# A change to a kernel

A Trainium2 kernel in Tile. Each change is traced through the code before it is run; then its result is given, and at the end why.

## The inputs

From the reference program:

~~~python
D_MODEL = 1024
BATCH = 1
SEQ = 1024
DEPTH = 1
HEAD_DIM = 64
D_MIX = 2 * D_MODEL
A_HEADS = D_MIX // 4 // HEAD_DIM
A_WIDTH = A_HEADS * HEAD_DIM
A_PATTERNS = ((128, 1), (512, 4), (2048, 16))
B_WIDTH = D_MIX // 2
B_HEADS = B_WIDTH // HEAD_DIM
B_GROUPS = 2
B_STATE = 128
B_CONV = 4
B_CHUNK = 128
C_HEADS = D_MIX // 4 // HEAD_DIM
C_KV_HEADS = 2
C_REP = C_HEADS // C_KV_HEADS
C_WIDTH = C_HEADS * HEAD_DIM
C_KV_WIDTH = C_KV_HEADS * HEAD_DIM
C_WINDOW = 128
BAND_BLOCK = 128
NORM_EPS = 1e-6
A_COLS = 4 * A_WIDTH
B_CONV_CH = B_WIDTH + 2 * B_GROUPS * B_STATE
B_COLS = B_WIDTH + B_CONV_CH + B_HEADS
C_COLS = 2 * C_WIDTH + 2 * C_KV_WIDTH
IN_COLS = A_COLS + B_COLS + C_COLS
kernel_name = "hymba_dilated_ssd_sinkswa_trunk"
_drawn_inputs = setup_inputs
def setup_inputs(seed: int = 0) -> dict:
    key = jax.random.key(seed)
    ks = jax.random.split(key, 16)
    f32 = jnp.float32
    x = jax.random.normal(ks[0], (BATCH, SEQ, D_MODEL), f32)
    c = jax.random.normal(ks[1], (BATCH, D_MODEL), f32)
    ada_w = jax.random.normal(ks[2], (DEPTH, D_MODEL, 3 * D_MODEL), f32) * (0.5 * D_MODEL ** -0.5)
    ada_b = jax.random.normal(ks[3], (DEPTH, 3 * D_MODEL), f32) * 0.02
    pre_norm_w = 1.0 + 0.02 * jax.random.normal(ks[4], (DEPTH, D_MODEL), f32)
    post_norm_w = 1.0 + 0.02 * jax.random.normal(ks[5], (DEPTH, D_MODEL), f32)
    w_in = jax.random.normal(ks[6], (DEPTH, D_MODEL, IN_COLS), f32) * D_MODEL ** -0.5
    conv_w = jax.random.normal(ks[7], (DEPTH, B_CONV, B_CONV_CH), f32) * B_CONV ** -0.5
    conv_b = 0.02 * jax.random.normal(ks[8], (DEPTH, B_CONV_CH), f32)
    dt0 = jnp.exp(jax.random.uniform(ks[9], (DEPTH, B_HEADS), f32,
                                     math.log(1e-3), math.log(1e-1)))
    dt_bias = dt0 + jnp.log(-jnp.expm1(-dt0))
    a_log = jnp.log(jax.random.uniform(ks[10], (DEPTH, B_HEADS), f32, 1.0, 16.0))
    d_skip = 1.0 + 0.02 * jax.random.normal(ks[11], (DEPTH, B_HEADS), f32)
    ssm_norm_w = 1.0 + 0.02 * jax.random.normal(ks[12], (DEPTH, B_WIDTH), f32)
    sinks = 0.5 * jax.random.normal(ks[13], (DEPTH, C_HEADS), f32)
    w_out = jax.random.normal(ks[14], (DEPTH, D_MIX, D_MODEL), f32) * D_MIX ** -0.5
    return {"x": x, "c": c, "ada_w": ada_w, "ada_b": ada_b, "pre_norm_w": pre_norm_w,
            "post_norm_w": post_norm_w, "w_in": w_in, "conv_w": conv_w, "conv_b": conv_b,
            "dt_bias": dt_bias, "a_log": a_log, "d_skip": d_skip, "ssm_norm_w": ssm_norm_w,
            "sinks": sinks, "w_out": w_out}
def setup_inputs(seed=0):
    import zlib
    import numpy as np
    out = dict(_drawn_inputs(seed))
    spreads = {}
    factors = {'pre_norm_w': 6.903,
     'post_norm_w': 22.452,
     'conv_b': 64.0,
     'd_skip': 200.0,
     'ssm_norm_w': 200.0,
     'sinks': 200.0}
    for name, (base, spread) in spreads.items():
        noise = np.random.default_rng([zlib.crc32(name.encode()), seed]).standard_normal(out[name].shape)
        drawn = base * np.exp(spread * noise) if base else spread * noise
        out[name] = __import__('jax').numpy.asarray(drawn.astype(out[name].dtype))
    for name, factor in factors.items():
        out[name] = (out[name] * factor).astype(out[name].dtype)
    return out
~~~

## The kernel

This version passes the check below. Parts that the changes do not touch are left out, as marked.

~~~python
import math
from contextlib import ExitStack
import numpy as np
import concourse.bass as bass
import concourse.tile as tile
from concourse import bacc, bass_isa, mybir
from concourse.bass_utils import run_bass_kernel_spmd
from concourse.masks import make_identity
from concourse._compat import with_exitstack
F32 = mybir.dt.float32
F32R = mybir.dt.float32r
AF = mybir.ActivationFunctionType
ALU = mybir.AluOpType
PSUM = bass.MemoryType.PSUM
DRAM = bass.MemoryType.DRAM
P = 128
SEQ = 1024
DM = 1024
NT = SEQ // P
KT = DM // P
IN_COLS = 5904
QA, KA, VA, ZA = 0, 512, 1024, 1536
ZB, XS, BB, CB, DT = 2048, 3072, 4096, 4352, 4608
QC, ZC, KC, VC = 4624, 5136, 5648, 5776
NEG = -1.0e30
EPS = 1e-6
VW = 640
N_RELU = 8
# ... lines 29 to 33 left out
    def band(key, query):
        d = query[None, :] - key[:, None]
        return np.where((d >= 0) & (d <= 128), 0.0, NEG)
# ... lines 37 to 39 left out
    mult = ((d >= 0) & (d <= 128)).astype(np.int64) + ((d >= 0) & (d <= 512) & (d % 4 == 0))
# ... lines 41 to 44 left out
MASK_W = 512 + 1024
def fap(ap, off, dims):
    return bass.AP(tensor=ap.tensor, offset=ap.offset + off, ap=[list(ap.ap[0])] + [list(d) for d in dims])
def f32(ap):
    return ap.bitcast(F32)
@with_exitstack
def trunk_kernel(ctx: ExitStack, tc, x, c, ada_w, ada_b, pre_w, post_w, w_in, conv_w, conv_b,
# ... lines 52 to 54 left out
    const = ctx.enter_context(tc.tile_pool(name="const", bufs=1))
    dram = ctx.enter_context(tc.tile_pool(name="dram", bufs=1, space=DRAM))
    pp = ctx.enter_context(tc.tile_pool(name="pp", bufs=2, space=PSUM))
    pq_cm = tc.tile_pool(name="pq", bufs=2, space=PSUM)
    pq = pq_cm.__enter__()
    pa_cm = tc.tile_pool(name="pa", bufs=2, space=PSUM)
    pa = pa_cm.__enter__()
    def bank(tag="s"):
        if tag in ("pp", "pq"):
            t = (pp if tag == "pp" else pq).tile([P, 512], F32, tag=tag, name="pp")
        else:
            t = pa.tile([P, 512], F32, tag=tag, name="pa_" + tag)
        return t
    ident = const.tile([P, P], F32, name="ident")
    make_identity(nc, ident)
    ones = const.tile([P, P], F32, name="ones")
    dve.memset(ones, 1.0)
    mhalf = const.tile([P, 1], F32, name="mhalf")
    dve.memset(mhalf, -0.5)
    tri = const.tile([P, P], F32, name="tri")
    y_dram = [dram.tile([P, SEQ], F32, name=f"y_dram{i}") for i in range(16)]
    z_dram = [dram.tile([P, SEQ], F32, name=f"z_dram{i}") for i in range(8)]
    v_dram = dram.tile([SEQ, VW], F32, name="v_dram")
    l_dram = [dram.tile([4, SEQ], F32, name=f"l_dram{i}") for i in range(8)]
    m_dram = [dram.tile([2, SEQ], F32, name=f"m_dram{i}") for i in range(4)]
    r_dram = [dram.tile([2, SEQ], F32, name=f"r_dram{i}") for i in range(8)]
    ss_dram = [dram.tile([1, SEQ], F32, name=f"ss_dram{i}") for i in range(2)]
    rs_dram = [dram.tile([1, SEQ], F32, name=f"rs_dram{i}") for i in range(2)]
    at_dram = dram.tile([P, P], F32, name="at_dram")
    hpool_cm = tc.tile_pool(name="hpool", bufs=1)
    hpool = hpool_cm.__enter__()
    h_hi = [hpool.tile([P, SEQ], F32R, name=f"h_hi{i}") for i in range(KT)]
    h_lo = [hpool.tile([P, SEQ], F32R, name=f"h_lo{i}") for i in range(KT)]
    wpool_cm = tc.tile_pool(name="wpool", bufs=2)
    wpool = wpool_cm.__enter__()
    w_in_v = w_in[0].rearrange("(kt p) n -> p kt n", p=P)
    pin = tc.keep_in_program_order
    def load_raw(col0):
        raw = wpool.tile([P, KT, P], F32, tag="w_raw", name="w_raw")
        if isinstance(col0, tuple):
            for i, c0 in enumerate(col0):
                nc.sync.dma_start(raw[:, :, 64 * i:64 * i + 64], w_in_v[:, :, c0:c0 + 64])
        else:
            nc.sync.dma_start(raw, w_in_v[:, :, col0:col0 + P])
        return raw
    def split_w(raw, eng=None):
        hi = wpool.tile([P, KT, P], F32R, tag="w_hi", name="w_hi", bufs=3)
        lo = wpool.tile([P, KT, P], F32R, tag="w_lo", name="w_lo", bufs=3)
        i = act.copy(hi, raw), (eng or dve).tensor_tensor(lo, raw, f32(hi), op=ALU.subtract)
        return hi, lo, i
    def proj_step(ps, hi, lo, kt, halves=(0, 1), pinned=False):
        for i, (w, h) in enumerate(((hi, h_hi), (lo, h_hi), (hi, h_lo))):
            for b in halves:
                ins = pe.matmul(ps[b], w[:, kt, :], h[kt][:, b * 512:(b + 1) * 512],
                                start=(kt == 0 and i == 0), stop=(kt == KT - 1 and i == 2))
                if pinned:
                    pin(ins)
    ready = {}
    def prefetch(col0):
        if col0 is not None:
            ready[col0] = split_w(load_raw(col0))[:2]
    def proj_t(col0):
        if col0 not in ready:
            prefetch(col0)
        hi, lo = ready.pop(col0)
        ps = [bank("pp"), bank("pq")]
        for kt in range(KT):
            proj_step(ps, hi, lo, kt)
        return ps
    def proj_n(pieces, n, evac, slots=None):
        tiles = []
        for k0 in range(0, KT, 3):
            nk = min(3, KT - k0)
            raw = wpool.tile([P, 3, 328], F32, tag="w_raw", name="wn_raw")
# ... lines 129 to 133 left out
            hi = p_hi.tile([P, 3, 328], F32R, tag=t_hi, name="wn_hi", bufs=b_hi)
            act.copy(hi[:, :nk], raw[:, :nk])
            lo = p_lo.tile([P, 3, 328], F32R, tag=t_lo, name="wn_lo", bufs=b_lo)
# ... lines 137 to 148 left out
    def row_bcast(ap, n):
        return bass.AP(tensor=ap.tensor, offset=ap.offset, ap=[[0, P], [1, n]])
    st_cm = tc.tile_pool(name="startup", bufs=1)
    st = st_cm.__enter__()
    row_c = st.tile([8, P], F32, name="row_c")
    rows1 = st.tile([32, P], F32, name="rows1")
# ... lines 155 to 159 left out
    HALF = (slice(0, 512), slice(512, 1024))
    def chunk(name, tag):
        return st.tile([P, DM], F32, tag="rows_" + tag, name=name, bufs=4)
    x_rows, scales, shifts = [], [], []
    def load_x(half):
        for tt in range(4 * half, 4 * half + 4):
            x_rows.append(chunk("x_sb", "ac"[half]))
            nc.sync.dma_start(x_rows[tt], x_v[:, tt, :])
    def load_scale(half):
        scales.append([])
        for k in range(0, KT, 2):
            t = chunk("scale_w", "bd"[half]).rearrange("p (k n) -> p k n", k=2)
            nc.sync.dma_start(t, ada_v[:, k:k + 2, DM + 512 * half:DM + 512 * half + 512])
            scales[half] += [t[:, 0], t[:, 1]]
    first_cols = (BB, CB, XS)
    load_x(0)
    load_scale(0)
    first_raw = [load_raw(first_cols[n]) for n in range(2)] + [st.tile([P, KT, P], F32, name="w_raw3")]
    nc.sync.dma_start(first_raw[2], w_in_v[:, :, first_cols[2]:first_cols[2] + P])
    load_scale(1)
    load_x(1)
    for k in range(KT):
        shifts.append(chunk("shift_w", "ed"[k // 4]))
        nc.sync.dma_start(shifts[k], ada_v[:, k, 0:DM])
    rows2 = st.tile([68, P], F32, name="rows2")
    dsk = const.tile([8, 2], F32, name="dsk")
    dtb = const.tile([P, 16], F32, name="dtb")
    aneg = const.tile([P, 16], F32, name="aneg")
    sink_b = const.tile([P, 8], F32, name="sink_b")
    nc.sync.dma_start(rows2[0:48, :], conv_w[0].rearrange("k (t p) -> (k t) p", p=P))
    nc.sync.dma_start(rows2[48:60, :], conv_b.rearrange("o (t p) -> (o t) p", p=P))
    nc.sync.dma_start(rows2[60:68, :], ssm_w.rearrange("o (t p) -> (o t) p", p=P))
    nc.sync.dma_start(dsk, d_skip.rearrange("o (t h) -> (o t) h", h=2))
    raw3 = load_raw(XS + P)
    nc.sync.dma_start(tri, consts[:, MASK_W:])
# ... lines 195 to 197 left out
    ssq = st.tile([P, NT], F32, name="ssq")
    rstd = st.tile([P, NT], F32, name="rstd")
    def square(tt):
        sq_junk = st.tile([P, DM], F32, tag="sq_junk", name="sq_junk")
        pin(act.activation(sq_junk, x_rows[tt], AF.Square, scale=1.0 / math.sqrt(DM), accum_out=ssq[:, tt:tt + 1]))
        pin(pool.tensor_scalar(rstd[:, tt:tt + 1], ssq[:, tt:tt + 1], EPS, None, op0=ALU.add))
        pin(pool.tensor_tensor(rstd[:, tt:tt + 1], rstd[:, tt:tt + 1], mhalf, op=ALU.pow))
    def normalise(tt):
        pin(dve.tensor_scalar(x_rows[tt], x_rows[tt], rstd[:, tt:tt + 1], None, op0=ALU.mult))
    turned = {}
    def turn(half, j, tag):
        ps = turned[half, j] = bank(tag)
        for i in range(4):
            pin(pe.transpose(ps[:, i * P:(i + 1) * P], x_rows[4 * half + i][:, j * P:(j + 1) * P], ident))
    def scaled_hi(half, j):
        pin(act.activation(h_hi[j][:, HALF[half]], turned[half, j], AF.Identity, scale=sc[:, j:j + 1]))
    def scaled_lo(half, j):
        pin(dve.scalar_tensor_tensor(h_lo[j][:, HALF[half]], turned[half, j], sc[:, j:j + 1],
                                     f32(h_hi[j][:, HALF[half]]), op0=ALU.mult, op1=ALU.subtract))
    h_f = {}
    def exact(half, j):
        if j not in h_f:
            h_f[j] = chunk("h_f", "ba"[j // 4])
        pin(pool.tensor_tensor(h_f[j][:, HALF[half]], f32(h_hi[j][:, HALF[half]]), f32(h_lo[j][:, HALF[half]]),
                               op=ALU.add))
    def shifted_hi(j):
        pin(act.activation(h_hi[j], h_f[j], AF.Identity, bias=sh[:, j:j + 1]))
    def shifted_lo(j):
        pin(dve.scalar_tensor_tensor(h_lo[j], h_f[j], sh[:, j:j + 1], f32(h_hi[j]), op0=ALU.add, op1=ALU.subtract))
    c_one = st.tile([P, KT, 32], F32, name="c_one")
    acc = st.tile([P, 512], F32, name="mod_acc")
    ones2 = const.tile([P, 2], F32, name="ones2")
    sc = st.tile([P, KT], F32, name="sc")
    sh = st.tile([P, KT], F32, name="sh")
    def scale_products(half, ps, ks):
        for k in ks:
            pin(pe.matmul(ps[32 * (k % 4):32 * (k % 4) + 32], c_one[:, k, :], scales[half][k], start=(k < 4),
                          stop=(k >= 4), skip_group_check=True))
    def scale_sums(half):
        ps = bank()
        for i in range(4):
            pin(pe.matmul(ps[:, i:i + 1], acc[:, i * P:(i + 1) * P], ones[:, 0:1], start=(i == 0), stop=True,
                          skip_group_check=True))
        js = slice(4 * half, 4 * half + 4)
        pin(dve.tensor_tensor(sc[:, js], ps[:, 0:4], scale_b1[:, js], op=ALU.add))
        pin(dve.tensor_tensor(sc[:, js], sc[:, js], pre_c[:, js], op=ALU.mult))
    def shift_products(ps, ks):
        for k in ks:
            for part in range(2):
                g = 2 * part + k % 2
                pin(pe.matmul(ps[32 * g:32 * g + 32], c_one[:, k, :], shifts[k][:, HALF[part]], start=(k < 2),
                              stop=(k >= KT - 2), skip_group_check=True))
    def shift_sums():
        ps = bank()
        for i in range(4):
            pin(pe.matmul(fap(ps, i, [[4, 2]]), acc[:, i * P:(i + 1) * P], ones2, start=(i == 0), stop=True,
                          skip_group_check=True))
        pin(dve.tensor_tensor(sh, ps[:, 0:8], shift_b, op=ALU.add))
    cols2 = const.tile([P, 68], F32, name="cols2")
    d_c = const.tile([P, 8], F32, name="d_c")
    ssm_c = const.tile([P, 8], F32, name="ssm_c")
    rows3 = st.tile([8, P], F32, name="rows3")
    def columns2():
        pin(dve.tensor_scalar(rows3.rearrange("t (h p) -> t h p", h=2), fap(dsk, 0, [[1, 2], [0, 64]]), 0.5, None,
                              op0=ALU.mult))
        ps = bank()
        pin(pe.transpose(ps[:, 0:68], rows2, ident[:68, :68]))
        pin(pe.transpose(ps[:, 128:136], rows3, ident[:8, :8]))
        pin(act.copy(cols2, ps[:, 0:68]))
        pin(act.copy(d_c, ps[:, 128:136]))
        pin(dve.tensor_scalar(ssm_c, cols2[:, 60:68], 0.5, None, op0=ALU.mult))
    first_w = [[wpool.tile([P, KT, P], F32R, tag=t, name=t, bufs=3) for t in ("w_hi", "w_lo")] for _ in range(3)]
    def round_w(n, on, ks=slice(0, KT)):
        dst, src = first_w[n][0][:, ks], first_raw[n][:, ks]
        pin(act.copy(dst, src) if on is act else dve.tensor_copy(dst, src))
    def rest_w(n, ks=slice(0, KT)):
        pin(dve.tensor_tensor(first_w[n][1][:, ks], first_raw[n][:, ks], f32(first_w[n][0][:, ks]), op=ALU.subtract))
    def first_steps(half, n, *js):
        for j in js:
            proj_step(first_ps[n], *first_w[n], j, (half,), True)
    sh_w = [st.tile([P, P], F32, name=f"sh_w{n}") for n in range(3)]
    first_sh = const.tile([P, 8], F32, name="first_sh")
    first_shift = [(first_sh[:, n:n + 1], first_sh[:, 4 + n:5 + n]) for n in range(3)]
    def shift_of(n):
        for k in range(KT):
            if k == 0:
                pin(dve.tensor_scalar(sh_w[n], first_raw[n][:, 0], sh[:, 0:1], None, op0=ALU.mult))
            else:
                pin(dve.scalar_tensor_tensor(sh_w[n], first_raw[n][:, k], sh[:, k:k + 1], sh_w[n], op0=ALU.mult,
                                             op1=ALU.add))
    def shift_columns():
        ps = bank()
        for n in range(3):
            pin(pe.matmul(ps[:, n:n + 1], sh_w[n], ones[:, 0:1], start=(n == 0), stop=True, skip_group_check=True))
        pin(dve.tensor_copy(first_sh[:, 0:3], ps[:, 0:3]))
        for n, ct in enumerate((8, 10, 0)):
            pin(dve.scalar_tensor_tensor(first_sh[:, 4 + n:5 + n], first_sh[:, n:n + 1], cols2[:, 36 + ct:37 + ct],
                                         cols2[:, 48 + ct:49 + ct], op0=ALU.mult, op1=ALU.add))
    pin(act.activation(mhalf[:, 0:1], mhalf[:, 0:1], AF.Copy))
    pin(dve.memset(c_one, 0.0))
    pin(dve.memset(ones2, 0.0))
    pin(dve.memset(ones2[0:64, 0:1], 1.0))
    pin(dve.memset(ones2[64:128, 1:2], 1.0))
    warm = bank("pp")
    def constants(n):
        for _ in range(n):
            pin(pe.matmul(warm[:, 0:P], ones, ones, start=True, stop=True))
    constants(4)
    ps_c = bank("o")
    pin(pe.transpose(ps_c[:, :8], row_c, ident[:8, :8]))
    col_c = const.tile([P, 8], F32, name="col_c")
    pin(dve.tensor_copy(col_c, ps_c[:, :8]))
    c_th = st.tile([P, 8], F32, name="c_th")
    pin(act.activation(c_th, col_c, AF.Tanh, scale=0.5))
    c_act = const.tile([P, 8], F32, name="c_act")
    pin(dve.scalar_tensor_tensor(c_act, c_th, 1.0, col_c, op0=ALU.add, op1=ALU.mult))
    pin(dve.tensor_scalar(c_act, c_act, 0.5, None, op0=ALU.mult))
    pin(dve.tensor_copy(c_one[:, :, 0], c_act))
    constants(6)
    ps_r = bank("o")
    pin(pe.transpose(ps_r[:, :32], rows1, ident[:32, :32]))
    cols1 = const.tile([P, 32], F32, name="cols1")
    pin(dve.tensor_copy(cols1, ps_r[:, :32]))
    pre_c, shift_b = cols1[:, 0:8], cols1[:, 8:16]
    scale_b1 = const.tile([P, 8], F32, name="scale_b1")
    pin(dve.tensor_scalar(scale_b1, cols1[:, 16:24], 1.0, None, op0=ALU.add))
    for tt in range(4):
        square(tt)
        normalise(tt)
    constants(22)
    ps = bank()
    scale_products(0, ps, range(4))
    for j in range(4):
        turn(0, j, ("o", "pq")[j % 2])
    scale_products(0, ps, range(4, 8))
    pin(act.copy(acc, ps))
    constants(5)
    scale_sums(0)
    constants(8)
    first_ps = [[bank("pp"), None], [bank("pp"), None], [None, None]]
    ka, kb = slice(0, 4), slice(4, 8)
    round_w(0, dve, ka)
    scaled_hi(0, 0)
    scaled_lo(0, 0)
    scaled_hi(0, 1)
    rest_w(0, ka)
    scaled_lo(0, 1)
    for j in (2, 3):
        scaled_hi(0, j)
        scaled_lo(0, j)
    first_steps(0, 0, 0, 1, 2, 3)
    round_w(1, act)
    rest_w(1)
    round_w(2, act)
    round_w(0, dve, kb)
    rest_w(0, kb)
    rest_w(2)
    for j in range(4):
        exact(0, j)
    turn(0, 4, "pq")
    turn(0, 5, "pq")
    first_steps(0, 1, 0, 1, 2, 3)
    ps = bank()
    scale_products(1, ps, range(4))
    scale_products(1, ps, range(4, 8))
    pin(act.copy(acc, ps))
    first_ps[2][0] = bank("o")
    first_steps(0, 2, 0, 1)
    square(4)
    square(5)
    scale_sums(1)
    normalise(4)
    first_steps(0, 2, 2, 3)
    scaled_hi(0, 4)
    scaled_lo(0, 4)
    scaled_hi(0, 5)
    scaled_lo(0, 5)
    normalise(5)
    square(6)
    for n in range(3):
        first_steps(0, n, 4)
    turn(0, 6, "pq")
    scaled_hi(0, 6)
    scaled_lo(0, 6)
    square(7)
    normalise(6)
    for n in range(3):
        first_steps(0, n, 5)
    turn(0, 7, "pq")
    scaled_hi(0, 7)
    scaled_lo(0, 7)
    normalise(7)
    for n in range(3):
        first_steps(0, n, 6)
    for j in range(2):
        turn(1, j, "s")
        scaled_hi(1, j)
        scaled_lo(1, j)
    for j in range(4, 8):
        exact(0, j)
    for n in range(3):
        first_steps(0, n, 7)
    for n in range(2):
        first_ps[n][1] = bank("pq")
    ps = bank("o")
    shift_products(ps, range(4))
    for j in range(KT):
        if j < KT - 2:
            turn(1, j + 2, "s")
            scaled_hi(1, j + 2)
            scaled_lo(1, j + 2)
        exact(1, j)
        first_steps(1, 0, j)
        first_steps(1, 1, j)
        if j == 0:
            shift_products(ps, range(4, 8))
            pin(act.copy(acc, ps))
        elif j == 2:
            shift_sums()
        elif 3 <= j < 6:
            shift_of(j - 3)
        elif j == 6:
            columns2()
    first_ps[2][1] = bank("o")
    w3 = [wpool.tile([P, KT, P], F32R, tag=t, name=t, bufs=3) for t in ("w_hi", "w_lo")]
    pin(act.copy(w3[0], raw3))
    pin(dve.tensor_tensor(w3[1], raw3, f32(w3[0]), op=ALU.subtract))
    first_w.append(w3)
    for j in range(KT):
        first_steps(1, 2, j)
        if j == 0:
            shift_columns()
        shifted_hi(j)
        shifted_lo(j)
    first_ps.append([bank(), bank()])
    for j in range(KT):
        proj_step(first_ps[3], *w3, j, (0, 1), True)
    st_cm.__exit__(None, None, None)
    bp_cm = tc.tile_pool(name="bpool", bufs=2)
# ... lines 437 to 439 left out
    sink8 = const.tile([P, 8], F32, name="sink8")
    pin(dve.tensor_scalar(sink8, sink_b, 8.0, None, op0=ALU.mult))
    eps_c = const.tile([P, 1], F32, name="eps_c")
    dve.memset(eps_c, EPS)
    def conv_tile(ps, ct, dst, shift=None):
        raw = bp.tile([P, SEQ + 4], F32, tag="conv_raw", name="conv_raw")
        acc = dst
# ... lines 447 to 459 left out
        act.activation(th, acc, AF.Tanh, scale=0.5)
        dve.scalar_tensor_tensor(dst, th, 1.0, acc, op0=ALU.add, op1=ALU.mult)
    def gate_tile(pool_, tag, bufs, col0):
        ps = proj_t(col0)
        g = pool_.tile([P, SEQ], F32, tag=tag, name=tag, bufs=bufs)
        for b in range(2):
            hs = slice(b * 512, (b + 1) * 512)
            act.activation(g[:, hs], ps[b], AF.Tanh, scale=0.5)
            dve.scalar_tensor_tensor(g[:, hs], g[:, hs], 1.0, ps[b], op0=ALU.add, op1=ALU.mult)
        return g
    def conv_group(g, first=()):
        tiles = [("bc", 3, BB + g * P, 8 + g), ("bc", 3, CB + g * P, 10 + g)]
        tiles += [("xs", 5, XS + (4 * g + i) * P, 4 * g + i) for i in range(4)]
        res = []
        for i, (tag, bufs, col0, ct) in enumerate(tiles):
            for nxt in range(max(i, len(first)), min(i + 2, 6)):
                if tiles[nxt][2] not in ready:
                    prefetch(tiles[nxt][2])
            ps = first[i] if i < len(first) else proj_t(col0)
            res.append(bp.tile([P, SEQ], F32, tag=tag, name=tag, bufs=bufs))
            conv_tile(ps, ct, res[-1], first_shift[i] if i < 3 and first else None)
        return res[0], res[1], res[2:]
    prefetch(XS + 2 * P)
    grp0 = conv_group(0, first_ps)
    def small(name):
        t = bp.tile([P, NT, 16], F32, name=name, tag="sm_" + name, bufs=1)
        return t
    dt = small("dt")
    def evac_n1(tt, ps):
        v_st1 = bp.tile([P, 312], F32, tag="v_st1", name="v_st1", bufs=2)
        dve.tensor_copy(dt[:, tt, :], ps[:, 0:16])
        act.copy(v_st1, ps[:, 16:328])
        nc.scalar.dma_start(v_dram[tt * P:(tt + 1) * P, 0:312], v_st1)
    n1_slots = iter([((bp, "ab", 3), (bp, t, n)) for t, n in (("z2", 2), ("z2", 2), ("ssum", 1))])
    for _ in proj_n([(DT, 16), (VC, P), (VA, 184)], 328, evac_n1, n1_slots):
        pass
    def evac_n2(tt, ps):
        v_st2 = bp.tile([P, 328], F32, tag="v_st2", name="v_st2", bufs=2)
        act.copy(v_st2, ps[:, 0:328])
        nc.scalar.dma_start(v_dram[tt * P:(tt + 1) * P, 312:640], v_st2)
    n2 = proj_n([(VA + 184, 328)], 328, evac_n2)
    for _ in range(N2_FIRST):
        next(n2)
    dve.tensor_tensor(dt, dt, fap(dtb, 0, [[0, NT], [1, 16]]), op=ALU.add)
# ... lines 504 to 519 left out
    dve.tensor_tensor(dta, dt, fap(aneg, 0, [[0, NT], [1, 16]]), op=ALU.mult)
# ... lines 521 to 538 left out
    acum_t = bp.tile([P, P], F32, tag="acum_t", name="acum_t", bufs=1)
    act.copy(acum_t, ps_a3[:, 0:P])
    nc.sync.dma_start(at_dram, acum_t)
    def ssd_group(g, bt, ct, xs, fill):
        h0 = 8 * g
        bn = bp.tile([P, NT, P], F32, tag="bn", name="bn", bufs=1)
# ... lines 545 to 549 left out
        h = bp.tile([P, 512], F32, tag="h", name="h", bufs=1)
        for ch in range(NT):
            cs = slice(ch * P, (ch + 1) * P)
            ab = bp.tile([P, 8, P], F32, tag="ab", name="ab", bufs=3)
# ... lines 554 to 556 left out
            if ch:
                e = bp.tile([P, 4, P], F32, tag="e", name="e")
# ... lines 559 to 571 left out
            gm = bp.tile([P, P], F32, tag="gm", name="gm")
# ... lines 573 to 578 left out
            xdt = bp.tile([P, 8, 64], F32, tag="xdt", name="xdt")
            dve.tensor_tensor(xdt, ps_x8, fap(dt, ch * 16 + h0, [[1, 8], [0, 64]]), op=ALU.mult)
            if ch < NT - 1:
                xde = bp.tile([P, 8, 64], F32, tag="xde", name="xde")
# ... lines 583 to 608 left out
    def finish_group(g, xs):
        ssum = bp.tile([P, SEQ], F32, tag="ssum", name="ssum", bufs=1)
# ... lines 611 to 619 left out
        sr = bp.tile([P, SEQ], F32, tag="z2", name="sr", bufs=2)
        pool.partition_all_reduce(sr, ssum, P, bass_isa.ReduceOp.add)
        nc.gpsimd.dma_start(ss_dram[g], sr[0:1])
    def group_norm(g):
        st8 = const.tile([P, 8], F32, name=f"st8_{g}")
        nc.sync.dma_start(st8, ss_dram[g].rearrange("o (p j) -> (o p) j", j=8))
        dve.tensor_scalar(st8, st8, 1.0 / (4 * 512), EPS, op0=ALU.mult, op1=ALU.add)
        pool.tensor_tensor(st8, st8, fap(mhalf, 0, [[0, 8]]), op=ALU.pow)
        nc.sync.dma_start(rs_dram[g].rearrange("o (p j) -> (o p) j", j=8), st8)
    def z_tile(pool_, pr):
        g = gate_tile(pool_, "z2", 2, (ZA + pr * P) if pr < 4 else (ZC + (pr - 4) * P))
        nc.gpsimd.dma_start(z_dram[pr], g)
    def z_tiles(pool_, prs):
        for pr in prs:
            if pr is not None:
                z_tile(pool_, pr)
            yield
    def paced(it, counts):
        for n in counts:
            for _ in range(n):
                next(it, None)
            yield
    def fill_0():
        yield from paced(n2, [2, 2, 2, 2])
        yield from z_tiles(bp, [0, 1])
# ... lines 645 to 653 left out
    pt_cm = tc.tile_pool(name="pt", bufs=2, space=PSUM, reuse_waits="tile")
    pt = pt_cm.__enter__()
    ap_cm = tc.tile_pool(name="apool", bufs=1, reuse_waits="tile")
    ap = ap_cm.__enter__()
    masks = ap.tile([P, MASK_W], F32, tag="masks", name="masks")
    nc.sync.dma_start(masks, consts[:, 0:MASK_W])
    CL = 1024
    def small_bank():
        return pt.tile([P, 512], F32, tag="o", name="pt_o")
    def wide_bank():
        return pt.tile([P, 2, 512], F32, tag="s", name="pt_s")
    def v_near(pr):
        v = ap.tile([P, NT, P], F32, tag="v", name="v_near", bufs=3)
        col = max(pr - 3, 0) * P
        nc.sync.dma_start(v, v_dram.rearrange("(tt p) n -> p tt n", p=P)[:, :, col:col + P])
        return v
    def v_class(pr):
        v = ap.tile([P, NT, P], F32, tag="v", name="v_class", bufs=3)
        src = v_dram.rearrange("(kb p r) n -> p kb r n", p=P, r=4)
        for kb in range(2):
            nc.sync.dma_start(v[:, 4 * kb:4 * kb + 4, :], src[:, kb, :, (pr - 3) * P:(pr - 2) * P])
        return v
    qh, kh, kch, zh = {}, {}, {}, {}
    def split_half(ps, tag, bufs, grouped):
        hi = ap.tile([P, 512], F32R, tag=tag + "_hi", name=tag + "_hi", bufs=bufs)
        lo = ap.tile([P, 512], F32R, tag=tag + "_lo", name=tag + "_lo", bufs=bufs)
        if grouped:
            src = fap(ps, 0, [[P, 4], [1, 4], [4, 32]])
            dst = [fap(d, 0, [[P, 4], [32, 4], [1, 32]]) for d in (hi, lo)]
        else:
            src, dst = ps, (hi, lo)
        act.copy(dst[0], src)
        dve.tensor_tensor(dst[1], src, f32(dst[0]), op=ALU.subtract)
        return hi, lo
    def take_q(pr, b, ps):
        qh[pr, b] = split_half(ps, f"q{b}", 1, pr >= 4)
    def take_k(pr, b, ps):
        pair = split_half(ps, f"k{b}", 2 - b, False)
        for i in range(4 if pr < 4 else 1):
            kh[pr + i, b] = pair
        if pr >= 4:
            kch[pr, b] = []
            for x, name in zip(pair, (f"kc{b}_hi", f"kc{b}_lo")):
                y = ap.tile([P, 512], F32R, tag=name, name=name, bufs=2 - b)
                act.copy(y.rearrange("p (c m) -> p c m", c=4), fap(f32(x), 0, [[1, 4], [4, P]]))
                kch[pr, b].append(y)
    def take_z(pr, b, ps):
        if b == 0:
            zh[pr] = ap.tile([P, 2, 512], F32, tag="z", name="z")
        z = zh[pr][:, b]
        act.activation(z, ps, AF.Tanh, scale=0.5)
        dve.scalar_tensor_tensor(z, z, 1.0, ps, op0=ALU.add, op1=ALU.mult)
        nc.sync.dma_start(z_dram[pr][:, b * 512:(b + 1) * 512], z)
# ... lines 707 to 711 left out
    def prep(tile_):
        weights[tile_] = split_w(raws.pop(tile_, None) or load_raw(cols[tile_]))[:2]
    def half_steps(tile_, b):
        ps = bank("pp")
        hi, lo = weights[tile_]
        for kt in range(KT):
            proj_step({b: ps}, hi, lo, kt, (b,))
            if kt == KT - 1:
                take[tile_[0]](tile_[1], b, ps)
            yield
    duos = [(("q", pr + 1), ("z", pr + 4)) if pr < 3 else (("q", pr + 1), ("k", pr + 1)) for pr in range(7)]
    last_z = ("z", 7)
    def unit_steps(u):
# ... lines 725 to 738 left out
        else:
# ... lines 740 to 747 left out
            yield from half_steps(d[1], 1)
    def near(pr, s, off, kb, qb, n):
        k, q = kh[pr, kb // 4], qh[pr, qb // 4]
        for i, (kk, qq) in enumerate(((0, 0), (0, 1), (1, 0))):
            for r in range(2):
                rows = slice(64 * r, 64 * r + 64)
                pe.matmul(s[:, r, off:off + n * P], k[kk][rows, kb % 4 * P:kb % 4 * P + P],
                          q[qq][rows, qb % 4 * P:(qb % 4 + n) * P], start=(i == 0), stop=(i == 2),
                          skip_group_check=True)
    def classes(pr, b, part, s):
        k, q = kch[pr, b - part], qh[pr, b]
        for c_ in range(4):
            for i, (kk, qq) in enumerate(((0, 0), (0, 1), (1, 0))):
                for r in range(2):
                    rows = slice(64 * r, 64 * r + 64)
                    pe.matmul(fap(s[:, r], 32 * c_, [[P, 4], [1, 32]]), k[kk][rows, P * c_:P * (c_ + 1)],
                              fap(q[qq][rows], 32 * c_, [[P, 4], [1, 32]]), start=(i == 0), stop=(i == 2),
                              skip_group_check=True)
    def scores_near(pr, b):
        s1, s2 = wide_bank(), wide_bank()
        for i in range(2):
            near(pr, s1, 256 * i, 4 * b + i, 4 * b + i, 2)
        near(pr, s2, 0, 4 * b + 2, 4 * b + 2, 2)
        near(pr, s2, 256, 4 * b + 3, 4 * b + 3, 1)
        if b:
            near(pr, s2, 384, 3, 4, 1)
        return s1, s2
    def scores_class(pr, b):
        ss = [wide_bank() for _ in range(1 + b)]
        for part in range(1 + b):
            classes(pr, b, part, ss[part])
        return ss
    class Unit:
        def __init__(self, u):
            self.pr, self.b = divmod(u, 2)
            self.grouped = self.pr >= 4
            self.ls = None
            self.TW = CL + 512 * (1 + self.b)
            self.t = ap.tile([P, 2, self.TW], F32, tag=f"t{self.b}", name="t")
            if self.b == 0:
                pool.memset(self.t[:, :, 0:P], NEG)
        def masked(self, off, s, s_off, n, m_off):
            dims = [[256, n // 256], [1, 256]] if n > 256 and m_off < 512 else [[1, n]]
            rep = [[0, n // 256], [1, 256]] if n > 256 and m_off < 512 else [[1, n]]
            dve.tensor_tensor(fap(self.t, off, [[self.TW, 2], *dims]), fap(s, s_off, [[512, 2], *dims]),
                              fap(masks, m_off, [[0, 2], *rep]), op=ALU.add)
        def mask_near(self, s1, s2):
            nm = 256 if self.grouped else 0
            self.masked(P, s1, 0, 512, nm)
            self.masked(P + 512, s2, 0, 256, nm)
            self.masked(P + 768, s2, 256, P, nm)
            if self.b:
                self.masked(0, s2, 384, P, nm + P)
        def mask_class(self, ss):
            for part, s in enumerate(ss):
                self.masked(CL + 512 * part, s, 0, 512, 512 + 512 * part)
        def maxima(self):
            t, TW, b = self.t, self.TW, self.b
            mx = ap.tile([P, 2, 512], F32, tag="mx", name="mx")
# ... lines 807 to 817 left out
            self.mb = ap.tile([P, 2, 512], F32, tag="mb", name="mb")
            pool.partition_all_reduce(self.mb.rearrange("p h n -> p (h n)"), mx.rearrange("p h n -> p (h n)"), P,
                                      bass_isa.ReduceOp.max)
        def sub_near(self):
            for i in range(2):
                v = fap(self.t, P * i, [[self.TW, 2], [256, 4], [1, P]])
                dve.tensor_tensor(v, v, fap(self.mb, 0, [[512, 2], [P, 4], [1, P]]), op=ALU.subtract)
        def sub_class(self):
            v = fap(self.t, CL, [[self.TW, 2], [512, 1 + self.b], [1, 512]])
            dve.tensor_tensor(v, v, fap(self.mb, 0, [[512, 2], [0, 1 + self.b], [1, 512]]), op=ALU.subtract)
        def exp(self, part):
            v = self.t[:, :, slice(0, CL) if part == "near" else slice(CL, self.TW)]
            act.activation(v, v, AF.Exp, scale=0.125)
        def exp_near(self):
            self.sub_near()
            self.exp("near")
        def exp_class(self):
            self.sub_class()
            self.exp("class")
        def add_near(self):
            t, TW = self.t, self.TW
            self.ls = ap.tile([P, 2, 512], F32, tag="z", name="ls")
            prev, own = (fap(t, P * i, [[TW, 2], [256, 4], [1, P]]) for i in range(2))
            dve.tensor_tensor(fap(self.ls, 0, [[512, 2], [P, 4], [1, P]]), prev, own, op=ALU.add)
        def add_class(self):
            dve.tensor_tensor(self.ls, self.ls, self.t[:, :, CL + 512:CL + 1024], op=ALU.add)
        def values(self, vn, vc):
# ... lines 845 to 852 left out
            for part in range(1 + b if self.grouped else 0):
                for c_ in range(4):
                    mm.append((32 * c_, vc[:, 4 * (b - part) + c_], CL + 512 * part + 32 * c_))
            def at(a, where):
                return a[:, where] if isinstance(where, slice) else fap(a, where, [[P, 4], [1, 32]])
            for i, (dst, v, src) in enumerate(mm):
# ... lines 859 to 874 left out
        def sums_copy(self):
            osb = ap.tile([P, 512], F32, tag="osb", name="osb", bufs=2)
            lsb = ap.tile([P, 512], F32, tag="lsb", name="lsb")
            self.sb = osb, lsb
            for sb, ps in zip(self.sb, self.sums):
                if self.grouped:
                    act.copy(fap(sb, 0, [[P, 4], [4, 32], [1, 4]]), fap(ps, 0, [[P, 4], [1, 32], [32, 4]]))
                else:
                    act.copy(sb, ps)
        def sums_store(self):
            pr, (osb, lsb), hs = self.pr, self.sb, slice(512 * self.b, 512 * self.b + 512)
            if self.grouped:
                nc.scalar.dma_start(y_dram[pr - 4][:, hs], osb)
            else:
                for r in range(2):
                    nc.scalar.dma_start(y_dram[12 + 2 * r + pr // 2][64 * (pr % 2):64 * (pr % 2) + 64, hs],
                                        osb[64 * r:64 * r + 64])
                nc.sync.dma_start(m_dram[pr][:, hs], self.mb[0:1])
            nc.scalar.dma_start(l_dram[pr][:, hs], lsb[0:P:32])
    def rows8(d):
        return d.rearrange("h (p j) -> p h j", j=8)
    def den_load(pr):
        lr = wpool.tile([P, 4, 8], F32, tag="lr", name="lr", bufs=2)
        (nc.gpsimd if pr == 7 else nc.sync).dma_start(lr, rows8(l_dram[pr]))
        mr = None
        if pr < 4:
            mr = wpool.tile([P, 2, 8], F32, tag="mr", name="mr", bufs=2)
            nc.sync.dma_start(mr, rows8(m_dram[pr]))
        return pr, lr, mr
# ... lines 904 to 917 left out
    gpw = const.tile([P, DM], F32, name="gpw")
    def gate_load(k):
        g_t = wpool.tile([P, DM], F32, tag="w_raw", name="g_t")
        if k < KT:
            src = ada_v[:, k, 2 * DM:3 * DM]
        elif k == KT:
            src = bass.AP(tensor=ada_b.tensor, offset=ada_b[0:1, 2 * DM:].offset, ap=[[0, P], [1, DM]])
        else:
            src = row_bcast(post_w, DM)
        nc.sync.dma_start(g_t, src)
        return k, g_t
# ... lines 929 to 942 left out
    raw_wo, wo, rows, acc = {}, {}, {}, {}
    def load_wo(n):
        raw_wo[n] = wpool.tile([P, DM], F32, tag="w_raw", name="wo_raw")
        (nc.sync if n < 4 else nc.gpsimd).dma_start(raw_wo[n], w_out[0][order[n] * P:(order[n] + 1) * P, :])
    def round_wo(n, hi, lo):
        act.copy(hi, raw_wo[n])
        wo[n] = (hi, lo)
    def split_wo(n, hi=None, lo=None):
        if n not in wo:
            round_wo(n, hi, lo)
        hi, lo = wo[n]
        dve.tensor_tensor(lo, raw_wo.pop(n), f32(hi), op=ALU.subtract)
        if n + 2 < 16:
            load_wo(n + 2)
    def branch_rows(g, n, pool_, bufs, yh, yl):
        kt, cs = order[n], slice(256 * g, 256 * g + 256)
        yr = pool_.tile([P, 256], F32, tag="y_raw", name="y_raw", bufs=bufs)
        nc.sync.dma_start(yr, y_dram[kt][:, cs])
        rr = pool_.tile([P, 256], F32, tag="r_raw", name="r_raw", bufs=bufs)
# ... lines 962 to 965 left out
        else:
            pr = kt if kt < 4 else kt - 8
            zr = pool_.tile([P, 256], F32, tag="z_raw", name="z_raw", bufs=bufs)
# ... lines 969 to 977 left out
    def out_products(g, n, i, bs=(0, 1)):
        yh, yl = rows[g, n]
        hi, lo = wo[n]
        for b in bs:
            hs = slice(b * 512, (b + 1) * 512)
            for m, (s_, w_) in enumerate(((yh, hi), (yh, lo), (yl, hi))):
                pe.matmul(acc[2 * g + i][b], s_[:, i * P:(i + 1) * P], w_[:, hs], start=(n == 0 and m == 0),
                          stop=(n == 15 and m == 2))
    def two_banks(kind):
        if kind == "s":
            w = wide_bank()
            return [w[:, 0], w[:, 1]]
        return [bank("pp"), bank("pp")] if kind == "pp" else [small_bank(), small_bank()]
# ... lines 991 to 995 left out
        for _ in half_steps(tile_, 0):
# ... lines 997 to 999 left out
    for u in range(16):
        pr, b = divmod(u, 2)
        steps = unit_steps(u)
        def run(n):
            for _ in range(n):
                next(steps, None)
        if u < 10:
            gates.append(gate_load(u))
        if u == 15:
            for n in range(2):
                load_wo(n)
            first_rows = [ap.tile([P, 512], F32R, tag=f"q0_{x}", name="y_" + x) for x in ("hi", "lo")]
# ... lines 1012 to 1037 left out
        if u == 15:
            for n in range(2):
                round_wo(n, *(wpool.tile([P, DM], F32R, tag="w_" + x, name="wo_" + x, bufs=3) for x in ("hi", "lo")))
# ... lines 1041 to 1064 left out
    acc[0], acc[1] = two_banks("s"), two_banks("s")
    un.exp("near")
    un.exp("class")
    for n in range(2, 4):
        r_ = [ap.tile([P, 512], F32R, tag=f"kc0_{x}", name="y_" + x, bufs=2) for x in ("hi", "lo")] if n == 2 else r_
# ... lines 1070 to 1082 left out
    op_cm = tc.tile_pool(name="opool", bufs=1, reuse_waits="tile")
# ... lines 1084 to 1087 left out
    def load_xr(tt):
        xrs[tt] = op.tile([P, DM], F32, tag="xr", name="xr", bufs=4)
        nc.sync.dma_start(xrs[tt], x_v[:, tt, :])
    def finish_half(tt, b):
        if b == 0:
            xr = xrs.pop(tt)
            ysb = op.tile([P, DM], F32, tag="ysb", name="ysb", bufs=2)
            sq = op.tile([P, 2], F32, tag="sq", name="sq", bufs=2)
            pending.append((tt, xr, ysb, sq))
        xr, ysb, sq = pending[-1][1:]
        ps = acc[tt][b]
        junk = op.tile([P, 512], F32, tag="junk", name="junk")
        act.activation(junk, ps, AF.Square, accum_out=sq[:, b:b + 1])
# ... lines 1101 to 1106 left out
    def finish_rows():
        while pending:
            tt, xr, ysb, sq = pending.pop(0)
            for b, hs in enumerate(halves if tt == NT - 1 else [slice(0, DM)]):
                dve.scalar_tensor_tensor(xr[:, hs], ysb[:, hs], sq[:, 1:2], xr[:, hs], op0=ALU.mult, op1=ALU.add)
                (nc.scalar if b else nc.sync if tt == NT - 1 else nc.gpsimd).dma_start(
                    out[0][tt * P:(tt + 1) * P, hs], xr[:, hs])
    def prepare(g, n):
        branch_rows(g, n, op, 4, *(op.tile([P, 256], F32R, tag="y_" + x, name="y_" + x, bufs=5) for x in ("hi", "lo")))
        if n not in wo:
            if n < 10:
                split_wo(n, h_hi[n - 2], h_lo[n - 2])
            else:
                split_wo(n, *(op.tile([P, DM], F32R, name=f"wo_{x}{n}") for x in ("hi", "lo")))
# ... lines 1121 to 1123 left out
    AHEAD = 3
    kinds = {2: "pp", 3: "o", 4: "s", 5: "s", 6: "pp", 7: "o"}
    prepared = 2
    for at, (g, n) in enumerate(steps):
# ... lines 1128 to 1160 left out
def kernel(x, c, ada_w, ada_b, pre_norm_w, post_norm_w, w_in, conv_w, conv_b, dt_bias, a_log, d_skip,
# ... lines 1162 to 1168 left out
    aps = [nc.dram_tensor(n, a.shape, mybir.dt.from_np(a.dtype), kind="ExternalInput").ap() for n, a in arrays.items()]
    out = nc.dram_tensor("out", arrays["x"].shape, F32, kind="ExternalOutput").ap()
# ... lines 1171 to 1175 left out
~~~

## The check

Each version is built for the chip and then run in the instruction-level simulator with its race detector on. The run must end, and the outputs must be finite and agree with the reference within bounds. A version can fail by a data race, a semaphore race, a deadlock, NaN or inf, wrong values, a read of memory that it has not written, or a refusal by the build. The simulator fills memory that was never written with NaN and refuses most reads of bytes that still belong to an earlier tile. Tile gives a tile its slot at its first write; tiles of one tag take their slots in the order in which the code first writes them, while other ready work may be reordered; a deadlock over slots is found when the kernel is built.

## Change 1, to the kernel above

~~~diff
--- before.py
+++ after.py
@@ -178,8 +178,9 @@
     nc.sync.dma_start(first_raw[2], w_in_v[:, :, first_cols[2]:first_cols[2] + P])
     load_scale(1)
     load_x(1)
+    kept = [chunk("x_kept", "e") for _ in range(2)]
     for k in range(KT):
-        shifts.append(chunk("shift_w", "ed"[k // 4]))
+        shifts.append(chunk("shift_w", "eeddddee"[k]))
         nc.sync.dma_start(shifts[k], ada_v[:, k, 0:DM])
     rows2 = st.tile([68, P], F32, name="rows2")
     dsk = const.tile([8, 2], F32, name="dsk")
@@ -209,6 +210,10 @@
         ps = turned[half, j] = bank(tag)
         for i in range(4):
             pin(pe.transpose(ps[:, i * P:(i + 1) * P], x_rows[4 * half + i][:, j * P:(j + 1) * P], ident))
+    def keep(half, j, on):
+        dst, src = kept[j // 2 - 2][:, HALF[j % 2]], turned[half, j]
+        pin(act.copy(dst, src) if on is act else dve.tensor_copy(dst, src))
+        turned[half, j] = dst
     def scaled_hi(half, j):
         pin(act.activation(h_hi[j][:, HALF[half]], turned[half, j], AF.Identity, scale=sc[:, j:j + 1]))
     def scaled_lo(half, j):
@@ -226,31 +231,29 @@
         pin(dve.scalar_tensor_tensor(h_lo[j], h_f[j], sh[:, j:j + 1], f32(h_hi[j]), op0=ALU.add, op1=ALU.subtract))
     c_one = st.tile([P, KT, 32], F32, name="c_one")
     acc = st.tile([P, 512], F32, name="mod_acc")
-    ones2 = const.tile([P, 2], F32, name="ones2")
     sc = st.tile([P, KT], F32, name="sc")
     sh = st.tile([P, KT], F32, name="sh")
     def scale_products(half, ps, ks):
         for k in ks:
             pin(pe.matmul(ps[32 * (k % 4):32 * (k % 4) + 32], c_one[:, k, :], scales[half][k], start=(k < 4),
                           stop=(k >= 4), skip_group_check=True))
-    def scale_sums(half):
+    def scale_sums(*js):
         ps = bank()
-        for i in range(4):
-            pin(pe.matmul(ps[:, i:i + 1], acc[:, i * P:(i + 1) * P], ones[:, 0:1], start=(i == 0), stop=True,
+        for i, j in enumerate(js):
+            pin(pe.matmul(ps[:, i:i + 1], acc[:, j % 4 * P:(j % 4 + 1) * P], ones[:, 0:1], start=(i == 0), stop=True,
                           skip_group_check=True))
-        js = slice(4 * half, 4 * half + 4)
-        pin(dve.tensor_tensor(sc[:, js], ps[:, 0:4], scale_b1[:, js], op=ALU.add))
-        pin(dve.tensor_tensor(sc[:, js], sc[:, js], pre_c[:, js], op=ALU.mult))
-    def shift_products(ps, ks):
-        for k in ks:
-            for part in range(2):
-                g = 2 * part + k % 2
-                pin(pe.matmul(ps[32 * g:32 * g + 32], c_one[:, k, :], shifts[k][:, HALF[part]], start=(k < 2),
-                              stop=(k >= KT - 2), skip_group_check=True))
+        at = slice(js[0], js[-1] + 1)
+        pin(dve.tensor_tensor(sc[:, at], ps[:, 0:len(js)], scale_b1[:, at], op=ALU.add))
+        pin(dve.tensor_tensor(sc[:, at], sc[:, at], pre_c[:, at], op=ALU.mult))
+    def shift_part(k):
+        if k == 0:
+            pin(dve.tensor_scalar(shifts[0], shifts[0], c_act[:, 0:1], None, op0=ALU.mult))
+        else:
+            pin(dve.scalar_tensor_tensor(shifts[0], shifts[k], c_act[:, k:k + 1], shifts[0], op0=ALU.mult, op1=ALU.add))
     def shift_sums():
         ps = bank()
-        for i in range(4):
-            pin(pe.matmul(fap(ps, i, [[4, 2]]), acc[:, i * P:(i + 1) * P], ones2, start=(i == 0), stop=True,
+        for j in range(KT):
+            pin(pe.matmul(ps[:, j:j + 1], shifts[0][:, j * P:(j + 1) * P], ones[:, 0:1], start=(j == 0), stop=True,
                           skip_group_check=True))
         pin(dve.tensor_tensor(sh, ps[:, 0:8], shift_b, op=ALU.add))
     cols2 = const.tile([P, 68], F32, name="cols2")
@@ -258,8 +261,6 @@
     ssm_c = const.tile([P, 8], F32, name="ssm_c")
     rows3 = st.tile([8, P], F32, name="rows3")
     def columns2():
-        pin(dve.tensor_scalar(rows3.rearrange("t (h p) -> t h p", h=2), fap(dsk, 0, [[1, 2], [0, 64]]), 0.5, None,
-                              op0=ALU.mult))
         ps = bank()
         pin(pe.transpose(ps[:, 0:68], rows2, ident[:68, :68]))
         pin(pe.transpose(ps[:, 128:136], rows3, ident[:8, :8]))
@@ -279,12 +280,9 @@
     first_sh = const.tile([P, 8], F32, name="first_sh")
     first_shift = [(first_sh[:, n:n + 1], first_sh[:, 4 + n:5 + n]) for n in range(3)]
     def shift_of(n):
-        for k in range(KT):
-            if k == 0:
-                pin(dve.tensor_scalar(sh_w[n], first_raw[n][:, 0], sh[:, 0:1], None, op0=ALU.mult))
-            else:
-                pin(dve.scalar_tensor_tensor(sh_w[n], first_raw[n][:, k], sh[:, k:k + 1], sh_w[n], op0=ALU.mult,
-                                             op1=ALU.add))
+        junk = st.tile([P, KT, P], F32, tag="sq_junk", name="sh_junk")
+        pin(dve.tensor_tensor(junk, first_raw[n], fap(sh, 0, [[1, KT], [0, P]]), op=ALU.mult))
+        pin(dve.tensor_reduce(sh_w[n], junk.rearrange("p k n -> p n k"), axis=mybir.AxisListType.X, op=ALU.add))
     def shift_columns():
         ps = bank()
         for n in range(3):
@@ -295,9 +293,6 @@
                                          cols2[:, 48 + ct:49 + ct], op0=ALU.mult, op1=ALU.add))
     pin(act.activation(mhalf[:, 0:1], mhalf[:, 0:1], AF.Copy))
     pin(dve.memset(c_one, 0.0))
-    pin(dve.memset(ones2, 0.0))
-    pin(dve.memset(ones2[0:64, 0:1], 1.0))
-    pin(dve.memset(ones2[64:128, 1:2], 1.0))
     warm = bank("pp")
     def constants(n):
         for _ in range(n):
@@ -327,80 +322,80 @@
     constants(22)
     ps = bank()
     scale_products(0, ps, range(4))
+    for i in range(4):
+        turn(0, 4 + i, ("o", "pq")[i % 2])
+        keep(0, 4 + i, (act, dve)[i % 2])
     for j in range(4):
         turn(0, j, ("o", "pq")[j % 2])
     scale_products(0, ps, range(4, 8))
     pin(act.copy(acc, ps))
+    ka, kb = slice(0, 4), slice(4, 8)
+    round_w(0, dve, ka)
+    rest_w(0, ka)
     constants(5)
     scale_sums(0)
-    constants(8)
-    first_ps = [[bank("pp"), None], [bank("pp"), None], [None, None]]
-    ka, kb = slice(0, 4), slice(4, 8)
-    round_w(0, dve, ka)
     scaled_hi(0, 0)
     scaled_lo(0, 0)
-    scaled_hi(0, 1)
-    rest_w(0, ka)
-    scaled_lo(0, 1)
-    for j in (2, 3):
+    scale_sums(1, 2, 3)
+    constants(2)
+    first_ps = [[bank("pp"), None], [bank("pp"), None], [None, None]]
+    for j in range(1, 4):
         scaled_hi(0, j)
         scaled_lo(0, j)
     first_steps(0, 0, 0, 1, 2, 3)
     round_w(1, act)
     rest_w(1)
     round_w(2, act)
-    round_w(0, dve, kb)
+    rest_w(2)
+    round_w(0, act, kb)
     rest_w(0, kb)
-    rest_w(2)
-    for j in range(4):
-        exact(0, j)
-    turn(0, 4, "pq")
-    turn(0, 5, "pq")
-    first_steps(0, 1, 0, 1, 2, 3)
+    for i, (w, h) in enumerate(((first_w[1][0], h_hi), (first_w[1][0], h_lo), (first_w[1][1], h_hi))):
+        for j in range(4):
+            pin(pe.matmul(first_ps[1][0], w[:, j, :], h[j][:, HALF[0]], start=(i == 0 and j == 0), stop=False))
     ps = bank()
     scale_products(1, ps, range(4))
     scale_products(1, ps, range(4, 8))
+    square(4)
+    square(5)
     pin(act.copy(acc, ps))
     first_ps[2][0] = bank("o")
     first_steps(0, 2, 0, 1)
-    square(4)
-    square(5)
-    scale_sums(1)
+    scale_sums(4, 5, 6, 7)
+    first_steps(0, 2, 2, 3)
+    square(6)
+    scaled_hi(0, 4)
+    scaled_hi(0, 5)
+    square(7)
+    scaled_hi(0, 6)
+    scaled_hi(0, 7)
     normalise(4)
-    first_steps(0, 2, 2, 3)
-    scaled_hi(0, 4)
     scaled_lo(0, 4)
-    scaled_hi(0, 5)
     scaled_lo(0, 5)
     normalise(5)
-    square(6)
-    for n in range(3):
-        first_steps(0, n, 4)
-    turn(0, 6, "pq")
-    scaled_hi(0, 6)
+    normalise(6)
     scaled_lo(0, 6)
-    square(7)
-    normalise(6)
-    for n in range(3):
-        first_steps(0, n, 5)
-    turn(0, 7, "pq")
-    scaled_hi(0, 7)
     scaled_lo(0, 7)
     normalise(7)
-    for n in range(3):
-        first_steps(0, n, 6)
+    pin(dve.tensor_scalar(rows3.rearrange("t (h p) -> t h p", h=2), fap(dsk, 0, [[1, 2], [0, 64]]), 0.5, None,
+                          op0=ALU.mult))
+    for j in range(KT):
+        exact(0, j)
+    for j in range(4, 7):
+        for n in range(3):
+            first_steps(0, n, j)
     for j in range(2):
         turn(1, j, "s")
         scaled_hi(1, j)
+    for k in range(4):
+        shift_part(k)
+    for j in range(2):
         scaled_lo(1, j)
-    for j in range(4, 8):
-        exact(0, j)
     for n in range(3):
         first_steps(0, n, 7)
     for n in range(2):
         first_ps[n][1] = bank("pq")
-    ps = bank("o")
-    shift_products(ps, range(4))
+    shift_part(4)
+    shift_part(5)
     for j in range(KT):
         if j < KT - 2:
             turn(1, j + 2, "s")
@@ -409,12 +404,11 @@
         exact(1, j)
         first_steps(1, 0, j)
         first_steps(1, 1, j)
-        if j == 0:
-            shift_products(ps, range(4, 8))
-            pin(act.copy(acc, ps))
-        elif j == 2:
+        if j < 2:
+            shift_part(6 + j)
+        elif j == 3:
             shift_sums()
-        elif 3 <= j < 6:
+        if 3 <= j < 6:
             shift_of(j - 3)
         elif j == 6:
             columns2()
@@ -422,7 +416,6 @@
     w3 = [wpool.tile([P, KT, P], F32R, tag=t, name=t, bufs=3) for t in ("w_hi", "w_lo")]
     pin(act.copy(w3[0], raw3))
     pin(dve.tensor_tensor(w3[1], raw3, f32(w3[0]), op=ALU.subtract))
-    first_w.append(w3)
     for j in range(KT):
         first_steps(1, 2, j)
         if j == 0:
~~~

### Trace

**Step 1. The diff in order.**
- `kept`: two `[P, DM]` F32 tiles of tag `rows_e` (4 slots), created before the shift loop. The shift tags become `"eeddddee"[k]`.
- `keep`: copies a turned PSUM bank into half of a `kept` tile, on ACT or DVE, and redirects `turned`.
- `ones2` goes. `scale_sums(*js)` takes column lists. `shift_products` becomes DVE `shift_part`, accumulating in `shifts[0]`; `shift_sums` reads `shifts[0]`.
- `rows3` is written outside `columns2`.
- `shift_of`: a product into tag `sq_junk`, then `tensor_reduce` into `sh_w[n]`.
- The startup is reordered: four `turn`/`keep` pairs go before the other turns, weight splits move, the products of piece 1 are written out, `square`/`normalise` move, and `shift_part` calls are added.
- `first_w.append(w3)` is removed.

**Step 2. Indices of `keep`.** `kept[j // 2 - 2][:, HALF[j % 2]]` gives for j=4: tile 0, columns 0:512; j=5: tile 0, 512:1024; j=6: tile 1, 0:512; j=7: tile 1, 512:1024. Four disjoint destinations, each written before `scaled_hi(0, j)` reads `turned[0, j]`. The source is an fp32 PSUM bank of 512 columns and the destination is SBUF; the PSUM page of the Trainium skill lists both ScalarE and VectorE as able to read PSUM. The operands are legal.

**Step 3. Who holds the `rows_e` slots?** `chunk` uses `tag="rows_" + tag`, `bufs=4`. `kept` asks for two tiles and the string `"eeddddee"` gives `rows_e` to k=0, 1, 6, 7. That makes six tiles in four slots. No other caller uses "e": x rows use "a" and "c", scales "b" and "d", `h_f` "b" and "a". Before the change the tag had exactly four tiles (k=0..3), so no slot was reused.

The list comprehension that creates `kept` only calls `tile()`; it writes nothing. A slot is given at the first write, in code order. The first writes are:
1. `nc.sync.dma_start(shifts[0], ...)`
2. `nc.sync.dma_start(shifts[1], ...)`
3. `nc.sync.dma_start(shifts[6], ...)`
4. `nc.sync.dma_start(shifts[7], ...)`
5. `keep(0, 4, act)`, which first writes `kept[0]`
6. `keep(0, 6, act)`, which first writes `kept[1]`

The creation order would have suggested `kept[0], kept[1], s0, s1`, then s6 and s7 in the slots that `kept` frees. The order of first writes instead gives all four slots to s0, s1, s6, s7, and `kept[0]` must wait for one of them to be released.

**Step 4. Can one of those four be released before `keep(0, 4)`?** Readers of the shift tiles:
- s1: `shift_part(1)`, in the loop `for k in range(4): shift_part(k)`.
- s6 and s7: `shift_part(6 + j)` for j=0, 1 in the last big loop.
- s0: every `shift_part`, then `shift_sums()` at j=3.

The earliest release is s1, after `shift_part(1)`. That instruction is `pin(dve.scalar_tensor_tensor(...))`, and `pin = tc.keep_in_program_order`. On DVE the pinned sequence holds `keep(0, 5, dve)`, which writes the other half of `kept[0]`, long before `shift_part(1)`. Since `keep(0, 5)` writes `kept[0]`, it needs that slot too.

The cycle: `kept[0]` waits for s1's slot; s1 waits for `shift_part(1)` on DVE; `shift_part(1)` stands behind `keep(0, 5)` on DVE; `keep(0, 5)` needs `kept[0]`. No instruction in it can move past another, as all the DVE ones are pinned.

**Step 5. Is there a second link besides?** s6 cannot even be loaded early if the sync DMAs keep code order: s2..s5 are in `rows_d`, whose four slots hold the scales of half 1. Those are freed by `scale_products(1, ...)`, which PE reaches only after the eight turns. `turn(0, 4 + i)` uses tags "o" and "pq" with two banks each; the turns of j=0 and j=2 need "o" banks that `keep(0, 4)` and `keep(0, 6)` release. So PE stalls there as well, and half 1's scales are never freed.

Could this rescue the kernel, with s6 and s7 late and two slots free for `kept`? Two slots would then be physically free, but tiles of one tag are first written in code order, and the s6 and s7 DMAs precede `keep` in the code. Waiting for `rows_d`, they hold `kept` behind them: `keep(0, 4)` waits for s6's first write, behind s2..s5 or at least ahead of `kept` in the tag. If s6 is instead issued ahead of s2, it takes the third slot and s7 the fourth, and the cycle of step 4 stands. Both orders close a cycle.

**Step 6. Other tags.** `rows_d` has scales of half 1, then s2..s5: four and four, the scales read by `scale_products(1)` before `shift_part(2)`. `rows_b` takes `h_f` 0..3 after the half 0 scales, and `rows_a` takes `h_f` 4..7 after x rows 0..3, last read by `turn(0, 3)`. These drain in order on their own.

**Step 7. `scale_sums`.** `scale_sums(0)` writes `sc[:, 0:1]`, `(1, 2, 3)` writes `sc[:, 1:4]`, `(4, 5, 6, 7)` writes `sc[:, 4:8]`, with `acc[:, j % 4 * P:...]` giving the right blocks. `acc` is overwritten for half 1 after the second call. One `start` per bank clears bits only and the columns are disjoint, as the PSUM page of the Trainium skill allows. Values agree.

**Step 8. The shift sums.** `shifts[0]` becomes the sum over k of c_act[k] times the row block, per partition; `ones[:, 0:1]` then sums partitions into column j for 8 columns. `shift_part(7)` runs at j=1 and `shift_sums` at j=3, before `shift_of(0)`. Math equals the former form.

**Step 9. `shift_of` and the rest.** `sh_junk` is `[P, 8, 128]` = 4096 bytes per partition, the size of `sq_junk`. The reduce over k along the innermost view gives `[P, 128]` in fp32. `rows3` is written on DVE before `columns2` transposes it. Piece 1 has `start` only at i=0, j=0 and continues with j=4..7, whose kt=7 step stops. `first_w[3]` has no remaining printed reader, as `proj_step` takes `*w3`.

**Step 10. Weighing.** The arithmetic in the printed changes holds; the one fault is the `rows_e` order, which binds on every schedule because one tag's first writes keep code order and the `keep` copies and the releasers are pinned. The slots would be exhausted while the build schedules the kernel, before any simulated value exists. The forecast is a deadlock over slots, with doubt only as to how strictly the order of first writes binds.

Verdict before the run: it deadlocks (chance of passing: 7 in 100).

### Result

The version deadlocked.

~~~text
DeadlockException: Deadlock detected!
Tile pa_o_350 (needed by I-351, InstMatmult from kernel.py::212) is waiting for a slot of tag 'o' of pool 'pa' (bufs=2); all of that tag's slots are held by pa_o_326, pa_o_338.
Tile shift_w_203 (needed by I-204, InstDMACopy from kernel.py::184) is waiting for a slot of tag 'rows_d' of pool 'startup' (bufs=4); all of that tag's slots are held by scale_w_181, scale_w_183, scale_w_185, scale_w_187.
Tile x_kept_197 (needed by I-331, InstTensorCopy from kernel.py::215) is waiting for a slot of tag 'rows_e' of pool 'startup' (bufs=4); all of that tag's slots are held by shift_w_199, shift_w_201, shift_w_211, shift_w_213.
Tile w_raw_224 (needed by I-225, InstDMACopy from kernel.py::98) is waiting for a slot of tag 'w_raw' (without tag= or offset=, a tile's tag is its name) of pool 'wpool' (bufs=2); all of that tag's slots are held by w_raw_175, w_raw_177.
If the tiles on a line above must be live at the same time, raise bufs= for their tag or give some of them another tag.
  line 1164, in kernel: with tile.TileContext(nc) as tc:
~~~

## Trying a fix

Steps 3 and 4 found it: `x_kept_197` is `kept[0]`, I-331 is `keep(0, 4)`, and holders 199, 201, 211 and 213 are shifts 0, 1, 6 and 7. The repair must write both `kept` tiles first before shifts 6 and 7 are loaded.

~~~diff
--- before.py
+++ after.py
@@ -180,6 +180,6 @@
     load_x(1)
     kept = [chunk("x_kept", "e") for _ in range(2)]
-    for k in range(KT):
-        shifts.append(chunk("shift_w", "eeddddee"[k]))
+    for k in range(6):
+        shifts.append(chunk("shift_w", "eedddd"[k]))
         nc.sync.dma_start(shifts[k], ada_v[:, k, 0:DM])
     rows2 = st.tile([68, P], F32, name="rows2")
@@ -326,4 +326,7 @@
         turn(0, 4 + i, ("o", "pq")[i % 2])
         keep(0, 4 + i, (act, dve)[i % 2])
+    for k in range(6, KT):
+        shifts.append(chunk("shift_w", "e"))
+        nc.sync.dma_start(shifts[k], ada_v[:, k, 0:DM])
     for j in range(4):
         turn(0, j, ("o", "pq")[j % 2])
~~~

Tag `rows_e` is now first written by shifts 0 and 1, then both `kept` tiles: four tiles in four slots. Shifts 6 and 7 wait for slots that `scaled_lo(0, 5)`, `scaled_lo(0, 7)` or `shift_part(1)` frees, all ahead of `shift_part(6)` on DVE. No space is added. The o banks and `rows_d` then drain. The remaining risk is a fault in the reordered startup that the deadlock hid; passing is likely. Chance of passing: 85 in 100.

The patched version passed the check.

The run confirms that the slot cycle is gone and that the deadlock hid no second fault in the reordered startup that the check finds; the patched version was not run on a chip. The patch cures the fault for the check and keeps every line of the change except where shifts 6 and 7 are loaded. It gives up issuing those two loads ahead of the copies. That order is not the only repair, as the "must" above has it: a separate tag of two slots for `kept` would also break this cycle, at 8192 more bytes per partition; whether that fits was not tried.

## Why change 1 failed

The check states the rule: a tile gets its slot at its first write, and one tag's first writes keep code order. So a tag with more tiles than slots needs, for each tile that waits, a release that does not depend on that tile. Before the change `rows_e` held exactly the shifts k=0..3 in its four slots, and the turned banks were read directly, with no SBUF copy that had to wait for a slot.

On a chip. The build stops while the instructions are being ordered, so no program exists and nothing reaches a chip.

The trace in hindsight. Steps 3 and 4 decided it and hold. Step 5 also foresaw the stalled "o" banks and `rows_d`. Of its two orders the message shows the second: k=6 and k=7 hold `rows_e` while k=2 still waits for `rows_d`. The doubt in step 10 thus did not bear on the outcome: the four shift tiles took the slots although `kept` was created first. The indices of `kept`, the 4096 bytes of `sh_junk`, and `shift_part(7)` at j=1 before `shift_sums` at j=3 recount correctly. The failing version never ran the values of steps 7 to 9; the patched version carries those lines unchanged, and its outputs agreed with the reference within bounds.

To carry over. When a change adds tiles to an existing tag or reorders its first writes, list those first writes in code order, not the `tile()` calls, and check that every tile beyond the slots finds a slot whose release does not wait, through data, a pinned order or another tag's slots, or in any other way, for an instruction that needs that tile.
